# A change to a kernel

A Trainium2 kernel in raw Bass. Each change is traced through the code before it is run; then its result is given, and at the end why.

## The inputs

From the reference program:

~~~python
D_MODEL = 1024
BATCH = 1
SEQ = 512
DEPTH = 2
DEC_BATCH = 8
DEC_SEQ = 16
PAST_LEN = 128
CHUNK = 64
EPS = 1e-6
BRANCHES = 4
A_HEADS = 8
A_KV_HEADS = 2
A_GROUP = A_HEADS // A_KV_HEADS
A_HEAD_DIM = 64
WINDOW = 128
A_WIN_CHUNKS = WINDOW // CHUNK
A_SCALE = A_HEAD_DIM ** -0.5
N_BUCKETS = 32
MAX_DISTANCE = 128
POOL_WINDOWS = (2, 4, 8, 16)
POOL_GROUPS = 4
POOL_GROUP_DIM = 128
POOL_WIDTH = POOL_GROUPS * POOL_GROUP_DIM
POOL_HIST = max(POOL_WINDOWS) - 1
C_HEADS = 8
C_Q_RANK = 256
C_KV_RANK = 128
C_NOPE_DIM = 64
C_ROPE_DIM = 32
C_V_DIM = 64
C_SCALE = (C_NOPE_DIM + C_ROPE_DIM) ** -0.5
ROPE_BASE = 10000.0
Q_BLOCK = 128
CONV_WIDTH = 512
CONV_K = 31
D_FF = -(-8 * D_MODEL // (3 * 256)) * 256
IN_SIZES = (A_HEADS * A_HEAD_DIM, A_KV_HEADS * A_HEAD_DIM, A_KV_HEADS * A_HEAD_DIM, POOL_WIDTH,
            C_Q_RANK, C_KV_RANK, C_ROPE_DIM, 2 * CONV_WIDTH, BRANCHES * D_MODEL)
IN_COLS = sum(IN_SIZES)
kernel_name = 'hybrid_streaming_encoder_step'
~~~

The reference program's inputs, by name, type and shape:

~~~text
x_prompt: float32 [1, 512, 1024]
x_sample: float32 [8, 16, 1024]
cache_mla_ckv: float32 [2, 8, 128, 128]
cache_mla_kpe: float32 [2, 8, 128, 32]
cache_swa_k: float32 [2, 8, 128, 2, 64]
cache_swa_v: float32 [2, 8, 128, 2, 64]
state_pool: float32 [2, 8, 15, 512]
state_conv: float32 [2, 8, 30, 512]
norm_mix: float32 [2, 1024]
norm_ffn: float32 [2, 1024]
norm_final: float32 [1024]
w_in: float32 [2, 1024, 6816]
swa_sinks: float32 [2, 8]
rel_bias: float32 [32, 8]
w_o_a: float32 [2, 512, 1024]
w_pool: float32 [2, 4, 128, 128]
pool_scale: float32 [2, 512]
w_o_b: float32 [2, 512, 1024]
c_q_norm: float32 [2, 256]
w_uq: float32 [2, 256, 768]
c_kv_norm: float32 [2, 128]
w_uk: float32 [2, 128, 512]
w_uv: float32 [2, 128, 512]
w_o_c: float32 [2, 512, 1024]
conv_w: float32 [2, 31, 512]
conv_b: float32 [2, 512]
conv_ln_g: float32 [2, 512]
conv_ln_b: float32 [2, 512]
w_o_d: float32 [2, 512, 1024]
w_out: float32 [2, 1024, 1024]
w_ff_gate: float32 [2, 1024, 2816]
w_ff_up: float32 [2, 1024, 2816]
w_ff_down: float32 [2, 2816, 1024]
~~~

## The kernel

This version passes the check below. Parts that the changes do not touch are left out, as marked.

~~~python
import math
from contextlib import ExitStack
import concourse.bass as bass
import numpy as np
from concourse import mybir
F32 = mybir.dt.float32
F32R = mybir.dt.float32r
ACT = mybir.ActivationFunctionType
ALU = mybir.AluOpType
AX = mybir.AxisListType
P = 128
L = 2
# ... lines 13 to 96 left out
FF_FLOW = (("gate", 0), ("up", 0), ("gate", 1), ("up", 1), ("gate", 2), ("up", 2),
           ("gate", 3), ("downs", (0, 1, 2)), ("up", 3), ("gate", 4), ("up", 4), ("gate", 5), ("up", 5),
           ("gate", 6), ("downs", (3, 4, 5)), ("up", 6), ("gate", 7), ("up", 7), ("gate", 8), ("up", 8),
           ("gate", 9), ("downs", (6, 7, 8)), ("up", 9), ("gate", 10), ("up", 10), ("units", 18, 4))
# ... lines 101 to 103 left out
POOL_OPS = {"gate": (0, 3), "up": (0, 3), "down": (0, 3, 4, 6)}
class Operand:
    def __init__(self, load, start, cols, summed, pool, count, quad):
        self.load, self.start, self.cols, self.summed = load, start, cols, summed
# ... lines 108 to 111 left out
class Quad:
    def __init__(self, kind, n, index, nk, pair=None, out=None, pairs=None):
        self.kind, self.n, self.index, self.nk = kind, n, index, nk
        self.pair, self.out, self.pairs = pair, out, pairs
        self.g = 0
        self.before = self.after = None
def _ff_operands():
    ops, loads, quads, units = [], [], [], []
    pool = dve = 0
    def add(load, start, cols, by_pool, summed=None, quad=None):
# ... lines 122 to 128 left out
        ops.append(Operand(load, start, cols, summed, by_pool, pool if by_pool else dve, quad))
# ... lines 130 to 135 left out
    def quad(q):
        by_pool = range(RING) if q.g == 0 else POOL_OPS[q.kind]
# ... lines 138 to 140 left out
        for i, (load, start, summed) in enumerate(((a, 0, None), (a + 1, HW, F_SUM3), (a, 0, F_SUM2), (a + 1, 0, None),
                                                   (a, HW, F_SUM1), (a + 1, 0, F_SUM4), (a + 1, HW, None))):
            add(load, start, cols, i in by_pool, summed, q)
    q = d = 0
    last = None
    for step in FF_FLOW:
        new = []
        if step[0] in ("gate", "up"):
            new.append(Quad(step[0], len(ops), q, 4, pair=step[1]))
            q += 1
        elif step[0] == "downs":
            for i in range(KT // 2):
                new.append(Quad("down", len(ops) + 7 * i, d, len(step[1]), out=i, pairs=step[1]))
# ... lines 154 to 157 left out
        for v in new:
            v.g, v.before = len(quads), last
            if last is not None:
                last.after = v
# ... lines 162 to 164 left out
FF_OPS, FF_LOADS, FF_QUADS, FF_UNITS, N_POOL, N_DVE, N_PAIRED, N_DOWNS = _ff_operands()
N_QUADS, N_FF_UNITS = len(FF_QUADS), len(FF_UNITS)
GATE_UP = {(v.pair, v.kind): v for v in FF_QUADS if v.kind != "down"}
DOWNS = {(v.pairs, v.out): v for v in FF_QUADS if v.kind == "down"}
USES = FF_G0 + N_FF_UNITS // 2
N_FULL = sum(1 for a in FF_LOADS if a.tiles * a.halves == KT)
N_DOWN3 = sum(1 for a in FF_LOADS if a.halves == 2) - 2 * N_PAIRED
class Signal:
    def __init__(self, sem, per_layer, credit=0):
        self.sem, self.per, self.credit = sem, per_layer, credit
    def at(self, layer, k):
        return layer * self.per + (k + self.credit)
def encoder(nc, io):
    ctx = ExitStack()
    with ctx:
# ... lines 180 to 184 left out
        at = 0
        h_hi, at = sb("h_hi", [P, KT, T], F32R, at)
        h_lo, at = sb("h_lo", [P, KT, T], F32R, at)
# ... lines 188 to 202 left out
        x, at = sb("x", [P, KT, T], F32, at)
        ident, at = sb("ident", [P, P], F32, at)
        ones, at = sb("ones", [P, P], F32, at)
        dup, at = sb("dup", [64, P], F32, at)
        cs, at = sb("cos_sin", [P, T], F32, at)
        bias_p_at = at
        bias_p, at = sb("bias_prompt", [P, 4, P], F32, at)
        bias_s, at = sb("bias_sample", [P, SKEYS], F32, at)
        vec, at = sb("vec", [P, NVEC], F32, at)
        gfin, at = sb("gain_final", [P, KT], F32, at)
        gmix, at = sb("gain_mix", [P, L * KT], F32, at)
        pinv, at = sb("pool_first", [P, 4, 16], F32, at)
        eps, at = sb("eps", [P, 1], F32, at)
        unused, at = sb("unused", [P, 1], F32, at)
        rcol, at = sb("rstd_tokens", [P, T // P], F32, at)
        sg, at = sb("gate", [P, T], F32, at)
        t2a, at = sb("prod0", [P, T], F32, at)
        t2b, at = sb("prod1", [P, T], F32, at)
        t2 = [t2a, t2b]
        sq_at = at
        sq0, at = sb("square0", [P, T], F32, at)
        sq1, at = sb("square1", [P, T], F32, at)
        sq = [sq0, sq1]
        rstd_at = at
        rstd, at = sb("rstd", [P, T], F32, at)
        ff_at = at
        wuq, at = sb("w_uq", [P, 2, NH * P], F32, at)
        wuk, at = sb("w_uk", [P, NH, P], F32, at)
        wuv, at = sb("w_uv", [P, NH * 64], F32, at)
        wpl_at = at
        wpl, at = sb("w_pool", [P, 4, P], F32, at)
        kTs_at = at
        kTs, at = sb("k_sample", [P, NB, SKEYS], F32, at)
        Vs_at = at
        Vs, at = sb("v_sample", [SKEYS, NB, P], F32, at)
        ccT, at = sb("ckv_cache_t", [P, NB, PAST], F32, at)
        cct, at = sb("ckv_cache_tok", [P, NB, P], F32, at)
        kpc, at = sb("kpe_cache", [P, NB, PAST], F32, at)
        ntk, at = sb("ckv_new_tok", [P, NB, P], F32, at)
# ... lines 242 to 310 left out
        gb, fb = [sg, t2a], [t2b, sq1]
# ... lines 312 to 332 left out
        G = [ctx.enter_context(nc.psum_tensor(f"gemm{s}", [P, 2, 512], F32)) for s in range(2)]
# ... lines 334 to 430 left out
        gate_raw = signal("gate_scaled", N_PAIRED)
        gate_sum = signal("gate_sum_scaled", N_PAIRED)
# ... lines 433 to 478 left out
        def ff_operand(n):
            op = FF_OPS[n]
            if op.summed in (None, F_SUM1):
                src = raw[op.load % 4][:, op.start:op.start + op.cols]
            else:
                src = weight_sum(op.quad, op.summed)
# ... lines 485 to 510 left out
        def _(eng):
# ... lines 512 to 520 left out
            for l in range(L):
# ... lines 522 to 560 left out
                    for s in range(2):
                        unit(i * 2 + (A_UNITS + KT + s), s, layer_of(io["ws_proj"], l * M_PAIRS + i * 2 + s), 4 * P)
                def merge_units(first, last):
                    with eng.Fori(first, last) as i:
                        unit(i * 2 + A_UNITS, 0, layer_of(io["ws_gate"], l * M_PAIRS + i), UW)
                        unit(i * 2 + (A_UNITS + 1), 1, layer_of(io["ws_proj"], l * M_PAIRS + i), 4 * P)
                merge_units(KT, KT + 5)
                eng.wait_ge(o_split.sem, o_split.at(l, 8))
                eng.dma_start(wukt[:, :], one("w_ukt")).then_inc(wukt_loaded.sem, 16)
                merge_units(KT + 5, M_PAIRS)
                with eng.Fori(0, KT // 2) as i:
                    for s in range(2):
                        unit(i * 2 + (A_UNITS + 2 * M_PAIRS + s), s,
                             layer_of(io["ws_out"], l * KT + i * 2 + s), UW)
                full, down, last = l * N_FULL, l * N_DOWN3, l * KT
                for r, load in enumerate(FF_LOADS):
                    if r < 2:
                        eng.wait_ge(w_split.sem, w_split.at(l, 2 * UNITS - 2 + 2 * r))
                    elif r < 4:
                        eng.wait_ge(unit_done.sem, unit_done.at(l, UNITS - 1))
                    else:
                        eng.wait_ge(lo_pool.sem, lo_pool.at(l, FF_LOADS[r - 4].pool))
                        if FF_LOADS[r - 4].dve:
                            eng.wait_ge(lo_dve.sem, lo_dve.at(l, FF_LOADS[r - 4].dve))
                    width = load.tiles * load.halves * P
                    if width == UW:
                        dst, src, full = raw[r % 4][:, :], layer_of(io["ws_ff"], full), full + 1
                    elif load.halves == 2:
                        dst = raw[r % 4][:, :].rearrange("p (b c) -> p b c", b=2)[:, :, 0:load.tiles * P]
                        src = layer_of(io["ws_fq"], down).rearrange("p (b c) -> p b c", b=2)
                        down += 1
                    else:
                        dst, src, last = raw[r % 4][:, 0:width], layer_of(io["ws_fd"], last), last + 1
                    eng.dma_start(dst, src).then_inc(ff_loaded[r % 4].sem, 16)
            for out in (hist_out, kv_out, outs):
                eng.wait_ge(out.sem, out.at(L, 0))
            for s in range(2):
                eng.wait_ge(final_out[s], 16 * KT // 2)
        @block.gpsimd
        def _(eng):
            eng.sem_inc(w_split.sem, w_split.credit)
            eng.sem_inc(lo_pool.sem, lo_pool.credit)
            for l in range(L):
                def split(pair, s, width):
                    eng.wait_ge(w_loaded[s].sem, w_loaded[s].at(l, pair * 16 + 16))
                    for part, cols in enumerate(parts(width)):
                        done = unit_done if part else part_done
                        eng.wait_ge(done.sem, done.at(l, pair * 2 + (s - 1)))
                        eng.sem_inc(passed["pool"], 1)
                        eng.tensor_copy(w_hi[s][:, cols], w_raw[s][:, cols]).then_inc(w_high.sem, 1)
                        eng.wait_ge(w_high.sem, w_high.at(l, pair * 4 + (2 * s + part + 1)))
                        eng.tensor_tensor(w_lo[s][:, cols], w_raw[s][:, cols],
                                          w_hi[s][:, cols].bitcast(F32), ALU.subtract).then_inc(w_split.sem, 1)
                def pairs(first, count, w0, w1):
                    with eng.Fori(0, count) as i:
                        split(i + first, 0, w0)
                        split(i + first, 1, w1)
                pairs(0, A_UNITS // 2, UW, UW)
                pairs(A_UNITS // 2, KT // 2, UW, UW)
                pairs(A_UNITS // 2 + KT // 2, KT // 2, 4 * P, 4 * P)
                pairs(A_UNITS // 2 + KT, M_PAIRS - KT, UW, 4 * P)
                pairs(A_UNITS // 2 + M_PAIRS, KT // 2, UW, UW)
                def operand_low(n):
                    if n < len(FF_OPS) and FF_OPS[n].pool:
                        src, hi, lo = ff_operand(n)
                        eng.wait_ge(op_high.sem, op_high.at(l, n + 1))
                        eng.tensor_tensor(lo, src, hi.bitcast(F32), ALU.subtract).then_inc(lo_pool.sem, 1)
                lo_half, hi_half = halves[0][1], halves[1][1]
                def quad(v):
                    gate, pair = v.kind == "gate", v.pair
                    def value(k, t, cols):
                        eng.wait_ge(gate_act.sem, gate_act.at(l, 4 * pair + k))
                        eng.tensor_tensor(gb[t][:, cols], gb[t][:, cols], rstd[:, cols], ALU.mult)\
                           .then_inc(gate_done.sem, 1)
                    def summed(k, t):
                        eng.wait_ge(p_sum.sem, p_sum.at(l, 2 * v.index + k))
                        eng.tensor_tensor(gb[t][:, hi_half], gb[t][:, hi_half], rstd[:, hi_half], ALU.mult)\
                           .then_inc(gate_sum.sem, 1)
                    for i in range(5, 10):
                        operand_low(v.n + i)
# ... lines 641 to 649 stand in the diff
                        value(3, 0, hi_half)
                        value(4, 1, lo_half)
                for n in range(RING):
                    operand_low(n)
                for step in FF_FLOW:
                    if step[0] in ("gate", "up"):
                        quad(GATE_UP[step[1], step[0]])
                    elif step[0] == "downs":
                        for i in range(KT // 2):
                            quad(DOWNS[step[1], i])
                    else:
                        for n in range(FF_UNITS[0] + RING, len(FF_OPS)):
                            operand_low(n)
        @block.tensor
        def _(eng):
            eng.sem_inc(unit_done.sem, unit_done.credit)
            eng.sem_inc(part_done.sem, part_done.credit)
            eng.sem_inc(op_done.sem, op_done.credit)
            eng.wait_ge(first_loaded, 16 * 5)
            eng.matmul(B[7][0:NH, 0:RELW], relb[:, :], hot[:, :], start=True, stop=True).then_inc(rel_product, 1)
            eng.wait_ge(rel_copied, 1)
            def busy(n, bank=7):
                for _ in range(n):
                    eng.matmul(B[bank][:, 0:P], ones[:, :], ones[:, :], start=True, stop=True)
            busy(10, 6)
            def product(l, unit, dst, s, k, kk, hi, lo, first=True, last=True):
                if k in (0, CUT):
                    eng.wait_ge(w_split.sem, w_split.at(l, unit * 2 + (2 if k else 1)))
                wh, wl = w_hi[s][:, k * P:(k + 1) * P], w_lo[s][:, k * P:(k + 1) * P]
                for part, (w, r) in enumerate(((wh, hi), (wh, lo), (wl, hi))):
                    for hf, cols in halves:
                        mm = eng.matmul(dst[:, hf, 0:HALF], w, r[k][:, cols] if r in (xu_hi, xu_lo) else r[:, k, cols],
                                        start=first and k == 0 and part == 0,
                                        stop=last and k == kk - 1 and part == 2)
                if k == CUT - 1:
                    mm.then_inc(part_done.sem, 1)
                if k == kk - 1:
                    mm.then_inc(unit_done.sem, 1)
            def products(l, unit, dst, s, kk, hi, lo, first=True, last=True, ready=None):
                for k in range(kk):
                    if ready:
                        ready(k)
                    product(l, unit, dst, s, k, kk, hi, lo, first, last)
            def layer_norm_sum(l, a):
                eng.wait_ge(sq_added.sem, sq_added.at(l, a * (KT - 1)))
                bank = fill(l, ("nsum", a))
                for j in range(T // P):
                    mm = eng.matmul(bank[:, j:j + 1], ssum[:, j * P:(j + 1) * P], ones[:, 0:1], start=True, stop=True)
                mm.then_inc(side.sem, 1)
            def spread_factor(l, a):
                for g, first, last in spreads:
                    eng.wait_ge(spread_ready.sem, spread_ready.at(l, 2 * a + g + 1))
                    bank = fill(l, ("norm", a, g))
                    eng.matmul(bank[:, 0:(last - first) * P], ones[:, :], t2b[:, first * P:last * P],
                               start=True, stop=True).then_inc(side.sem, 1)
            def fill(l, name):
                _, bank, k = BANK[name]
                eng.wait_ge(b_free[bank].sem, b_free[bank].at(l, k))
                return B[bank]
            for l in range(L):
                def psum(s, use):
                    eng.wait_ge(g_free[s].sem, g_free[s].at(l, 2 * use))
                def h_tile(first):
                    return lambda k: eng.wait_ge(h_ready.sem, h_ready.at(l, first + k + 1))
                for u in range(RAW_UNITS[l]):
                    psum(u % 2, u // 2)
                    for k in range(KT):
                        if u == 0:
                            eng.wait_ge(xu_ready.sem, xu_ready.at(l, k + 1))
                            if l and k == KT // 2:
                                layer_norm_sum(l, 0)
                            if l and k == KT - 1:
                                spread_factor(l, 0)
                        elif l == 0 and u == 2 and k == 0:
                            layer_norm_sum(l, 0)
                        elif l == 0 and u == 2 and k == 3:
                            spread_factor(l, 0)
                        product(l, u, G[u % 2], u % 2, k, KT, xu_hi, xu_lo)
                for u in range(RAW_UNITS[l], 6):
                    psum(u % 2, u // 2)
# ... lines 730 to 1079 left out
                def block_product(v, i, dst, name, fresh):
                    tiles, wh, wl = weights(v.n + i)
                    for k in range(tiles):
                        if v.kind == "down":
# ... lines 1084 to 1095 left out
                def quad(v):
# ... lines 1097 to 1099 left out
                    elif b.kind == "gate":
                        eng.wait_ge(gate_raw.sem, gate_raw.at(l, 2 * b.pair + 1))
                    elif b.kind == "up":
# ... lines 1103 to 1111 left out
                    elif b.kind == "down":
                        eng.wait_ge(x_add.sem, x_add.at(l, 6 * b.index + 1))
                    elif b.kind == "up":
# ... lines 1115 to 1131 left out
                for step in FF_FLOW:
                    if step[0] in ("gate", "up"):
# ... lines 1134 to 1159 left out
        def _(eng):
# ... lines 1161 to 1210 left out
            for l in range(L):
# ... lines 1212 to 1454 left out
                    bank = filled(eng, l, ("Sv", b))
                    eng.activation(oTs[:, :, NQ * b:NQ * b + NQ], heads(bank[:, 0:P]), ACT.Copy)\
                       .then_inc(freed(("Sv", b)), 1)
                def prompt_high(t):
                    if t == 0:
                        evacuated(eng, l, ("Cv", NH - 2))
                        evacuated(eng, l, ("Cv", NH - 1))
                        eng.wait_ge(unit_done.sem, unit_done.at(l, A_UNITS + 2 * KT * BRANCH_C))
                    eng.activation(o_hi[:, t, 0:NP], cout[:, t, 0:NP], ACT.Copy).then_inc(latent_high.sem, 1)
                c_exp(4 * NH, ("Ss", 0), SK)
                for b in range(NB):
                    if b + 1 < NB:
                        c_exp(4 * NH + b + 1, ("Ss", b + 1), SK)
                    if 1 <= b <= 4:
                        prompt_high(b - 1)
                    bank = filled(eng, l, ("St", b))
                    eng.activation(PT[b % 2][:, 0:2 * P], bank[:, 0:2 * P], ACT.Copy).then_inc(freed(("St", b)), 1)
                    if b:
                        s_out(b - 1)
                s_out(NB - 1)
                bank = filled(eng, l, "Su")
                eng.activation(o_hi[:, :, NP:T], bank[:, :].rearrange("p (t q) -> p t q", t=4), ACT.Copy)\
                   .then_inc(latent_high.sem, 1)
                eng.wait_ge(outs.sem, outs.at(l, 16 * 4))
                for s in range(2):
                    with eng.Fori(4 * s, 4 * s + 4) as m:
                        merge_gate(m + 3 * KT)
                        eng.wait_ge(merged.sem, merged.at(l, m + (3 * KT + 1)))
                        eng.activation(m_hi[:, bass.ds(m, 1), :], macc[:, bass.ds(m, 1), :], ACT.Copy)\
                           .then_inc(hi_ready.sem, 1)
                    tiles = slice(4 * s, 4 * s + 4)
                    eng.wait_ge(h_ready.sem, h_ready.at(l, KT + 4 * s + 4))
                    eng.wait_ge(x_parked.sem, x_parked.at(l, 16))
                    eng.dma_start(x[:, tiles, :], io["x_park"][:, tiles, :]).then_inc(x_back[s].sem, 16)
                def x_added(k, p0):
                    eng.wait_ge(g_free[k % 2].sem, g_free[k % 2].at(l, 2 * (p0 + k // 2) + 2))
                def cast(n):
                    op = FF_OPS[n]
                    if n >= RING:
                        eng.wait_ge(op_done.sem, op_done.at(l, n - RING + 1))
                    if op.summed is None:
                        eng.wait_ge(ff_loaded[op.load % 4].sem, ff_loaded[op.load % 4].at(l, 16 * (op.load // 4 + 1)))
                    else:
                        eng.wait_ge(t_made.sem, t_made.at(l, 4 * op.quad.g + op.summed + 1))
                    src, hi, _ = ff_operand(n)
                    eng.activation(hi, src, ACT.Copy).then_inc(op_high.sem, 1)
                lo_half, hi_half = halves[0][1], halves[1][1]
                def copied(src, dst):
                    eng.activation(dst, src, ACT.Copy).then_inc(p_copy.sem, 1)
                def act_hi(k):
                    gain = vec[:, V_GFFN + k:V_GFFN + k + 1]
                    eng.activation(hu_hi[:, k, lo_half], x[:, k, lo_half], ACT.Copy, scale=gain).then_inc(s_high.sem, 1)
                    eng.wait_ge(s_made.sem, s_made.at(l, sum_count(S3, k)))
                    eng.activation(s_hi[S3][:, k, :], s_sum[S3][:, k, :], ACT.Copy, scale=gain).then_inc(s_high.sem, 1)
                def sum_hi(name, k):
                    eng.wait_ge(s_made.sem, s_made.at(l, sum_count(name, k - 4)))
                    eng.activation(s_hi[name][:, k - 4, :], s_sum[name][:, k - 4, :], ACT.Copy).then_inc(s_high.sem, 1)
                sqrt_table()
                for k in range(KT):
                    x_added(k, A_UNITS // 2 + M_PAIRS)
                    if k < 4:
                        square_x(l, 0, k)
                        act_hi(k)
                    else:
                        gain = vec[:, V_GFFN + k:V_GFFN + k + 1]
                        eng.activation(t2b[:, HALF * (k % 2):HALF * (k % 2) + HALF], x[:, k, hi_half], ACT.Copy,
                                       scale=gain).then_inc(a_gained.sem, 1)
                        eng.activation(hu_hi[:, k, :], x[:, k, :], ACT.Copy, scale=gain).then_inc(s_high.sem, 1)
                        if k == KT - 1:
                            eng.wait_ge(op_done.sem, op_done.at(l, FF_QUADS[0].n + 1))
                            copied(QX, QY)
                        sum_hi(S2, k)
                        square_x(l, 0, k)
                        sum_hi(S1, k)
                        sum_hi(S4, k)
                    if k == 6:
                        for n in range(RING - 1):
                            cast(n)
                    elif k == 7:
                        cast(RING - 1)
# ... lines 1535 to 1540 stand in the diff
                def block_high_made(pair, name):
                    if name == A11:
                        eng.wait_ge(up_first.sem, up_first.at(l, pair + 1))
                        src = fb[0][:, lo_half]
                    elif name == A22:
                        eng.wait_ge(up_second.sem, up_second.at(l, pair + 1))
                        src = fb[1][:, hi_half]
                    elif name == A12:
                        eng.wait_ge(ff_value.sem, ff_value.at(l, 2 * pair + 2))
                        src = fb[1][:, lo_half]
                    else:
                        eng.wait_ge(block_sum.sem, block_sum.at(l, block_count(pair, name, SUMS)))
                        src = f_sum_value[pair, name][:, :]
                    eng.activation(f_hi[pair, name][:, :], src, ACT.Copy).then_inc(block_high.sem, 1)
                def quad(v):
                    n, b, gate = v.n, v.before, v.kind == "gate"
                    split = v.kind == "up" and v.pair in SPLIT_PAIRS
                    follows = b is not None and b.kind == "up" and b.pair in SPLIT_PAIRS
                    def done(i):
                        eng.wait_ge(op_done.sem, op_done.at(l, n + i + 1))
                    if b is not None:
# ... lines 1562 to 1567 stand in the diff
                    if b is not None and b.kind == "down":
                        eng.wait_ge(x_add.sem, x_add.at(l, 6 * b.index + 5))
                    elif b is not None and b.kind == "up":
                        eng.wait_ge(ff_value.sem, ff_value.at(l, 2 * b.pair + 1))
                    elif b is not None:
# ... lines 1573 to 1578 stand in the diff
                    elif b is not None and b.kind == "up":
                        eng.wait_ge(ff_value.sem, ff_value.at(l, 2 * b.pair + 2))
                    elif b is not None:
                        eng.wait_ge(gate_raw.sem, gate_raw.at(l, 2 * b.pair + 2))
                    copied(QY, QV)
                    copied(QY, u2)
                    cast(n + 7)
                    done(3)
                    if b is None:
                        factor_tokens(l, 1)
                    cast(n + 8)
                    if follows:
                        for name in (S3, S1, S2, S4):
                            block_high_made(b.pair, name)
                    done(4)
                    copied(QV, u4)
                    if b is None:
                        factor_spread(l, 1)
                    if gate:
                        eng.wait_ge(gate_raw.sem, gate_raw.at(l, 2 * v.pair + 1))
                        silu_block(gb[0][:, lo_half])
                    cast(n + 9)
                    if split:
                        block_high_made(v.pair, A11)
                    done(5)
                    cast(n + 10)
                    if gate:
                        eng.wait_ge(gate_sum.sem, gate_sum.at(l, 2 * v.pair + 1))
                        silu_block(gb[1][:, hi_half])
                    if split:
# ... lines 1609 to 1619 stand in the diff
                u = 0
                for step in FF_FLOW:
                    if step[0] in ("gate", "up"):
                        quad(GATE_UP[step[1], step[0]])
                        continue
                    if step[0] == "downs":
                        for i in range(KT // 2):
                            quad(DOWNS[step[1], i])
                        continue
                    for m in range(KT):
                        for part in range(2):
                            if FF_UNITS[u] + part + RING < len(FF_OPS):
                                cast(FF_UNITS[u] + part + RING)
                        x_added(m, USES - KT // 2)
                        square_x(l, 1, m)
                        if l + 1 < L:
                            x_high(l + 1, m)
                        u += 1
                sqrt_table()
            x_ready(L)
            eng.wait_ge(t_ready.sem, t_ready.at(L, 0))
            row_factor(L, 0)
            for k in range(KT):
                eng.wait_ge(final_t, k + 1)
                eng.dma_start(io["o_y"][k], x[:, k, :]).then_inc(final_out[k % 2], 16)
        @block.vector
        def _(eng):
            for s in range(2):
                eng.sem_inc(g_free[s].sem, 1)
            eng.sem_inc(t_ready.sem, 1)
            eng.sem_inc(h_ready.sem, 1)
            eng.sem_inc(lo_dve.sem, lo_dve.credit)
            eng.sem_inc(x_add.sem, x_add.credit)
            eng.memset(eps[:, :], EPS).then_inc(eps_set, 1)
            eng.wait_ge(rel_product, 1)
            eng.tensor_copy(relv[:, :], B[7][0:NH, 0:RELW]).then_inc(rel_copied, 1)
            def scaled(l, n, name):
                evacuated(eng, l, name(0))
                evacuated(eng, l, name(1))
                eng.reciprocal(rstd[:, :], rstd[:, :]).then_inc(rstd_ready.sem, 1)
                eng.wait_ge(rstd_ready.sem, rstd_ready.at(l, n + 1))
            def factor_spread(l, a):
                evacuated(eng, l, ("norm", a, 0))
                evacuated(eng, l, ("norm", a, 1))
            def row_factor(l, a):
                evacuated(eng, l, ("nsum", a))
                eng.reciprocal(rcol[:, :], rcol[:, :]).then_inc(rstd_ready.sem, 1)
                eng.wait_ge(rstd_ready.sem, rstd_ready.at(l, 4 * a + 1))
                for g, first, last in spreads:
                    n = last - first
                    eng.tensor_tensor(t2b[:, first * P:last * P].rearrange("p (j t) -> p j t", j=n),
                                      ident[:, :].unsqueeze(1).to_broadcast([P, n, P]),
                                      rcol[:, first:last].unsqueeze(2).to_broadcast([P, n, P]), ALU.mult)\
                       .then_inc(spread_ready.sem, 1)
                if a == 0:
                    factor_spread(l, a)
            def h_low(l, k):
                eng.wait_ge(hi_ready.sem, hi_ready.at(l, k + 1))
                eng.tensor_tensor(h_lo[:, k, :], t2[k % 2][:, :], h_hi[:, k, :].bitcast(F32), ALU.subtract)\
                   .then_inc(h_ready.sem, 1)
            def act_sums(l, k):
                def made(name):
                    eng.wait_ge(s_made.sem, s_made.at(l, sum_count(name, k - 4)))
                if k < 4:
                    eng.wait_ge(g_free[k % 2].sem, g_free[k % 2].at(l, 2 * (A_UNITS // 2 + M_PAIRS + k // 2) + 2))
                    eng.tensor_tensor(s_sum[S3][:, k, :], x[:, k, halves[1][1]], x[:, k, halves[0][1]],
                                      ALU.subtract).then_inc(s_made.sem, 1)
                    return
                gain, gain_k = (vec[:, V_GFFN + t:V_GFFN + t + 1] for t in (k - 4, k))
                s1, s2, s4 = (s_sum[name][:, k - 4, :] for name in (S1, S2, S4))
                eng.wait_ge(a_gained.sem, a_gained.at(l, k - 3))
                eng.scalar_tensor_tensor(s1, x[:, k - 4, halves[1][1]], gain, t2b[:, HALF * (k % 2):HALF * (k % 2) + HALF],
                                         ALU.mult, ALU.add).then_inc(s_made.sem, 1)
                made(S1)
                eng.scalar_tensor_tensor(s2, x[:, k - 4, halves[0][1]], gain, s1, ALU.mult, ALU.subtract)\
                   .then_inc(s_made.sem, 1)
                made(S2)
                eng.scalar_tensor_tensor(s4, x[:, k, halves[0][1]], gain_k, s2, ALU.mult, ALU.add)\
                   .then_inc(s_made.sem, 1)
            def act_low(l, k, name):
# ... lines 1700 to 1736 left out
            for l in range(L):
# ... lines 1738 to 1773 left out
                def glu(i):
# ... lines 1775 to 1792 left out
                    g, gate = G[1], gate1 if i == 1 else sg
                    eng.tensor_tensor(cvp[:, i, CH:CH + HALF], gate[:, 0:HALF], g[:, 0, 0:HALF], ALU.mult)\
                       .then_inc(g_free[1].sem, 1)
                    eng.tensor_tensor(cvp[:, i, CH + HALF:CH + NP], gate[:, HALF:NP], g[:, 1, 0:PT1], ALU.mult)
                    eng.tensor_tensor(cvs[:, i, :, CH:CH + NQ], heads(gate[:, NP:T]), heads(g[:, 1, PT1:HALF]), ALU.mult)\
# ... lines 1798 to 2065 left out
                def weight_sums(v, fourth):
# ... lines 2067 to 2070 left out
                    def made(k):
# ... lines 2072 to 2075 left out
                    if fourth:
                        made(2)
# ... lines 2078 to 2085 left out
                    made(1)
                    split_before(2)
                    eng.tensor_tensor(t2_, t3, b11, ALU.subtract).then_inc(t_made.sem, 1)
                    made(2)
# ... lines 2090 to 2117 left out
                lo_half, hi_half = halves[0][1], halves[1][1]
                def summed(src, other, dst):
                    eng.tensor_tensor(dst, src, other, ALU.add).then_inc(p_sum.sem, 1)
                def block_summed(pair, name):
                    value = f_sum_value[pair, name][:, :]
                    other = f_sum_value[pair, S1 if name == S2 else S2][:, :]
                    if name == S3:
                        eng.wait_ge(ff_value.sem, ff_value.at(l, 2 * pair + 1))
                        left, right, op = fb[0][:, hi_half], fb[0][:, lo_half], ALU.subtract
                    elif name == S1:
                        eng.wait_ge(up_second.sem, up_second.at(l, pair + 1))
                        left, right, op = fb[0][:, hi_half], fb[1][:, hi_half], ALU.add
                    elif name == S2:
                        eng.wait_ge(block_sum.sem, block_sum.at(l, block_count(pair, S1, SUMS)))
                        left, right, op = fb[0][:, lo_half], other, ALU.subtract
                    else:
                        eng.wait_ge(block_sum.sem, block_sum.at(l, block_count(pair, S2, SUMS)))
                        eng.wait_ge(ff_value.sem, ff_value.at(l, 2 * pair + 2))
                        left, right, op = fb[1][:, lo_half], other, ALU.add
                    eng.tensor_tensor(value, left, right, op).then_inc(block_sum.sem, 1)
                def block_low(pair, name):
                    src = {A11: fb[0][:, lo_half], A22: fb[1][:, hi_half], A12: fb[1][:, lo_half]}.get(name)
# ... lines 2140 to 2145 left out
                def next_sums(v, fourth):
                    if v.after is not None:
                        weight_sums(v.after, fourth)
                def next_low(v, n):
                    if v.after is not None:
                        operand_low(n)
                def quad(v):
                    n, q, pair, up, b = v.n, v.index, v.pair, v.kind == "up", v.before
                    split = up and pair in SPLIT_PAIRS
                    follows = b is not None and b.kind == "up" and b.pair in SPLIT_PAIRS
# ... lines 2156 to 2170 left out
                    if not up:
                        eng.tensor_tensor(gb[0][:, lo_half], rstd[:, lo_half], QX, ALU.mult).then_inc(gate_raw.sem, 1)
                    else:
# ... lines 2174 to 2176 left out
                        eng.tensor_tensor(fb[0][:, lo_half], gb[0][:, lo_half], QX, ALU.mult).then_inc(up_first.sem, 1)
# ... lines 2178 to 2181 left out
                    summed(corner(v), u4, QW if up else gb[1][:, hi_half])
                    if up:
                        gated(2)
                        eng.wait_ge(p_sum.sem, p_sum.at(l, 2 * q + 1))
                        eng.tensor_tensor(fb[1][:, hi_half], QW, gb[1][:, hi_half], ALU.mult).then_inc(up_second.sem, 1)
# ... lines 2187 to 2193 left out
                    summed(QZ, u2, QZ if up else gb[0][:, hi_half])
                    if up:
                        gated(3)
                        eng.wait_ge(p_sum.sem, p_sum.at(l, 2 * q + 2))
                        eng.tensor_tensor(fb[0][:, hi_half], QZ, gb[0][:, hi_half], ALU.mult).then_inc(ff_value.sem, 1)
                        done(6)
                        gated(4)
                        eng.tensor_tensor(fb[1][:, lo_half], gb[1][:, lo_half], QV, ALU.mult).then_inc(ff_value.sem, 1)
                    else:
                        done(6)
                        eng.tensor_tensor(gb[1][:, lo_half], rstd[:, lo_half], QV, ALU.mult).then_inc(gate_raw.sem, 1)
# ... lines 2205 to 2210 left out
                    elif up:
                        for t in range(2):
                            f_low(2 * pair + t, fb[t][:, :], 2 * pair + t - LAST_TILE)
                def down_quad(v):
# ... lines 2215 to 2225 left out
                    added(QW, m + 1, hi_half)
                    copied(4)
                    added(u2, m, hi_half)
                    done(3)
                    added(QX, m, lo_half)
# ... lines 2231 to 2233 left out
                    added(u4, m + 1, hi_half)
# ... lines 2235 to 2237 left out
                    added(QZ, m, hi_half)
                    next_low(v, n + 11)
                    done(6)
                    added(QV, m + 1, lo_half)
# ... lines 2242 to 2247 left out
                for step in FF_FLOW:
                    if step[0] in ("gate", "up"):
# ... lines 2250 to 2287 left out
def lay_out(d):
# ... lines 2289 to 2298 left out
    qa, ka, va, ub, cq, ckv, kpe, ud, gate = (w[:, :, a:b] for a, b in (
# ... lines 2300 to 2317 left out
    for step in FF_FLOW:
        if step[0] in ("gate", "up"):
            w_t = gate_t if step[0] == "gate" else up_t
# ... lines 2321 to 2343 left out
    out = {
        "x": xs.reshape(T, KT, P).transpose(2, 1, 0),
        "ws_in": np.stack([u[n] for n in UNIT_ORDER], 1).reshape(L * A_UNITS, P, UW),
        "ws_gate": cat([tiles(gate[:, :, DM * g:DM * g + DM]) for g in order], 1).reshape(L * M_PAIRS, P, UW),
# ... lines 2348 to 2374 left out
def kernel(**inputs):
# ... lines 2376 to 2379 left out
    io = {k: nc.dram_tensor(f"in_{k}", v.shape, F32, kind="ExternalInput").ap() for k, v in arrays.items()}
    for k, shape in OUTPUTS.items():
        io[k] = nc.dram_tensor(k, shape, F32, kind="ExternalOutput").ap()
    io["rel_scr"] = nc.dram_tensor("rel_scr", (NH, CHUNK, RELW), F32, kind="Internal").ap()
    io["x_park"] = nc.dram_tensor("x_park", (P, KT, T), F32, kind="Internal").ap()
# ... lines 2385 to 2399 left out
~~~

## The check

Each version is built for the chip and then run in the instruction-level simulator with its race detector on. The run must end, and the outputs must be finite and agree with the reference within bounds. A version can fail by a data race, a semaphore race, a deadlock, NaN or inf, wrong values, a read of memory that it has not written, or a refusal by the build. The simulator fills memory that was never written with NaN and refuses most reads of bytes that still belong to an earlier tile. The race detector takes semaphore waits and drains, with what follows from them, as order. Queue order serves between TensorE's matmuls and transposes, except in the row-tile case below; on another engine it does not order a compute instruction's write after an earlier compute instruction's read, whatever the distance. It also counts as data races, when nothing orders them, two engines on one PSUM bank and 32-partition quadrant, reads included; two matmuls from different row tiles of one tiling mode into one bank and quadrant; and two Pool instructions in which different Q7 cores both read or both write the same 16 partitions, the cores being counted from each operand's start partition. A wait on an engine's compute instruction covers its earlier compute instructions. Most reads of SBUF or PSUM bytes last written under another tensor's name are refused, padding included.

## Change 1, to the kernel above

~~~diff
--- before.py
+++ after.py
@@ -641,9 +641,9 @@
                     if gate:
                         value(1, 0, lo_half)
                         summed(1, 1)
+                        summed(2, 0)
                     operand_low(v.n + 10)
                     if gate:
-                        summed(2, 0)
                         value(2, 1, hi_half)
                     operand_low(v.n + 11)
                     if gate:
@@ -1535,6 +1535,10 @@
                 eng.wait_ge(ln_scaled.sem, ln_scaled.at(l, 4))
                 def silu_block(value):
                     eng.activation(value, value, ACT.Silu).then_inc(gate_act.sem, 1)
+                def last_silu(pair, t):
+                    made = gate_raw if t else gate_sum
+                    eng.wait_ge(made.sem, made.at(l, 2 * pair + 2))
+                    silu_block(gb[t][:, lo_half if t else hi_half])
                 def f_high(t, src, slot):
                     eng.wait_ge(ff_value.sem, ff_value.at(l, t + 1))
                     eng.activation(f_slot(slot)[0], src, ACT.Copy).then_inc(ff_high.sem, 1)
@@ -1562,6 +1566,8 @@
                         done(0)
                         copied(QX, QY)
                     cast(n + 5)
+                    if v.kind == "up" and b.kind == "gate":
+                        last_silu(v.pair, 0)
                     if follows:
                         block_high_made(b.pair, A12)
                     done(1)
@@ -1573,6 +1579,8 @@
                         eng.wait_ge(p_sum.sem, p_sum.at(l, 2 * b.index + 2))
                     copied(corner(v), QZ)
                     cast(n + 6)
+                    if v.kind == "up" and b.kind == "gate":
+                        last_silu(v.pair, 1)
                     done(2)
                     if b is not None and b.kind == "down":
                         eng.wait_ge(x_add.sem, x_add.at(l, 6 * b.index + 6))
@@ -1609,11 +1617,9 @@
                         block_high_made(v.pair, A22)
                     done(6)
                     cast(n + 11)
-                    if gate:
-                        eng.wait_ge(gate_sum.sem, gate_sum.at(l, 2 * v.pair + 2))
-                        silu_block(gb[0][:, hi_half])
-                        eng.wait_ge(gate_raw.sem, gate_raw.at(l, 2 * v.pair + 2))
-                        silu_block(gb[1][:, lo_half])
+                    if gate and v.after.kind == "down":
+                        last_silu(v.pair, 0)
+                        last_silu(v.pair, 1)
                     if v.kind == "up" and not split:
                         for t in range(2):
                             f_high(2 * v.pair + t, fb[t][:, :], 2 * v.pair + t - LAST_TILE)
~~~

### Trace

1. The diff, hunk by hunk.
   - Pool `quad`: `summed(2, 0)` moves from after `operand_low(v.n + 10)` to before it. It touches `gb[0][:, hi_half]`, `p_sum`, `gate_sum`, `lo_pool`.
   - Scalar: new helper `last_silu(pair, t)`, which waits for `gate_sum` (t=0) or `gate_raw` (t=1) at 2*pair+2 and applies Silu to `gb[0][:, hi_half]` or `gb[1][:, lo_half]`, incrementing `gate_act`.
   - Scalar `quad`: in an "up" quad preceded by a gate, `last_silu(v.pair, 0)` after `cast(n + 5)`.
   - The same with t=1 after `cast(n + 6)`.
   - The tail of the gate quad: the two Silus stay there only if `v.after.kind == "down"`.

2. Which gates defer? `FF_FLOW` gives gate 0, up 0, gate 1, up 1, gate 2, up 2, gate 3, downs, up 3, and so on. Gates 3, 6 and 9 are followed by downs, so they keep the Silus at their tail. Gates 0, 1, 2, 4, 5, 7, 8 and 10 are followed directly by the up of the same pair. The up 3 quad has `b.kind == "down"`, so it does not repeat them. Each gate gets exactly two late Silus, once. Every gate has an `after`, gate 10's being up 10, so `v.after.kind` does not fail. The new tests read `b.kind` only after `v.kind == "up"`, and every up has a predecessor. Per-layer counts stay right.

3. Order of `gate_act`. Per gate, the Silus are: `gb[0]` lo (1), `gb[1]` hi (2), `gb[0]` hi (3), `gb[1]` lo (4). After the change the order is the same, with 3 and 4 later. Pool's `value(k)` waits for 4*pair+k: 1 lo of 0, 2 hi of 1, 3 hi of 0, 4 lo of 1. The mapping holds for pair 0 (1..4) and pair 10 (41..44).

4. Order of Pool's `gate_sum`. `summed(1, 1)` makes 2*pair+1 and `summed(2, 0)` makes 2*pair+2; both still come in that order. The waits are `p_sum` 2*v.index+1 and +2, where index is the gate/up count. Vector makes the second through `summed(QZ, u2, ... gb[0][:, hi_half])`. Nothing writes `gb[0][:, hi_half]` between that and Pool's multiply.

5. Does Pool now block in a cycle? For a gate, Pool waits for `p_sum` 2 before `operand_low(n+10)`. Vector's second sum stands after its `done(...)` waits and needs `u2`, copied by Scalar after `done(2)`, and QZ. The Vector code between the sums is partly left out; the printed order is QX scaling, corner sum, then QZ/u2 sum, then `done(6)`. So the second sum precedes `done(6)`, and lies after whatever product completes QZ. If QZ needs product 5, i.e. operand n+5, that operand's low part was made earlier. Scalar's `cast(n + 10)` stands after `done(5)`. Operand n+10 is needed by the product four after n+6, so the sum does not depend on Pool's later work unless it needs operand n+10. `down_quad` adds QZ after `done(3)` and before `done(6)`; its uses of QZ thus end by product 5. Within one quad, products are n..n+6, so low n+10 is not needed. That cycle closes.

6. What does Pool's `value(1, 0, lo_half)` need? Silu 1 sits after `done(4)` and `gate_raw` 2*pair+1; that is unaffected.

7. Pool after the change at a deferring gate: `operand_low(n+10)`, `value(2)`, `operand_low(n+11)`, then `value(3)` and `value(4)`. Afterwards Pool enters the up quad with `operand_low(n'+5)`, where n' = n+7, i.e. operand n+12. `value(3)` waits for the Silu after Scalar's `cast(n'+5)`; `value(4)` for the Silu after `cast(n'+6)` = n+13. Pool therefore makes no low part of n+12 or later until Scalar has passed `done(1)` of the up quad and cast n+13. Scalar's `cast(n'+5)` waits for `op_done` of n'+5-RING+1, and `cast(n'+6)` for one more.

8. Do those waits need Pool operands not yet made? `done(0)` of the up quad needs product n'=n+7 and `done(1)` needs n'+1=n+8, both with low parts already through Pool (lows up to n+11 precede `value(3)`). `RING` is not printed, but `cast(n + 5)` comes after `done(0)`, which waits for n+1; the ring rule n+5-RING+1 ≤ n+1 fits RING = 5. Then `cast(n + 6)` needs n+2, met by `done(1)`. Low parts suffice.

9. The casts themselves: n'+5 and n'+6 need `t_made` if summed or `ff_loaded` if not. Operand n'+5 is index 5 of the up quad's successor minus two: indices 5 and 6 of seven are `(a + 1, 0, F_SUM4)` and `(a + 1, HW, None)` of the up quad. F_SUM4 comes from `weight_sums(v.after, fourth)`, run by Vector in the gate quad or at the up quad. The raw loads wait for `lo_pool` of `FF_LOADS[r - 4].pool`, the lows of an earlier load set; those of the load four back are long made. For F_SUM4, Vector in the gate must have run `made(...)` waits; the gate's Vector waits include `op_done`, casts and copies, and none is on Silu 3 or 4.

10. Does Scalar reach the Silu points? In the up quad, are there waits before `done(0)`? The diff context prints `done(0)`, `copied(QX, QY)`, `cast(n + 5)`. After Silu 3, `done(1)`, then a wait before `copied(corner(v), QZ)`: for a gate predecessor it is `p_sum` 2*b.index+2. With b a gate, that is Vector's second sum of the gate, already made. No dependence on `value(3)` there.

11. TensorE and Vector in the up quad: before writing QX, QY and so on, TensorE waits for `gate_raw` of the gate, not for `gate_act`. Vector's first use of Pool's values in the up quad is the multiply by `gb[0][:, lo_half]` (value 1), then `gated(2)`, `gated(3)`, `gated(4)`. `gated(3)` comes after `p_sum` inputs QZ and u2. Value 3 needs only Silu 3, cast and `done(0)`; value 4 needs `done(1)`, which is independent of Vector's `gated`. But `op_done` n'+1 needs the PSUM slot freed by Vector's gate work, made without `gated`.

12. Pool's lateness: the up quad's product i needs low n'+i; n'+5 = n+12 is next on Pool, after `value(4)`. TensorE reaches n'+4 without it, so `done(0)` and `done(1)` both complete. No cycle.

13. Data hazards of `gb`. Silu 3 writes `gb[0][:, hi_half]` after `gate_sum` 2*pair+2, which covers Pool's multiply, itself after Vector's sum. Silu 4 waits for `gate_raw` 2*pair+2, Vector's write to `gb[1][:, lo_half]`. Pool reads after `gate_act`. Vector reads after `gated`. The next gate's Vector writes to `gb` follow its own reads on the same queue; the waits that order them are partly left out, but neither read nor write moved, and Vector's `gated` waits still cover Pool and Scalar.

14. Does something rely on Scalar's later signals for having finished Silu 3 and 4? Vector overwrites `gb[0]` in the next gate, after `gated(3)` and `gated(4)` were waited. `gate_done` increments follow the Silus by Pool's waits, so order carries. `rstd` is read by Pool's multiplications; it is rewritten only at the next norm, after all gates.

15. A removed implication: Scalar formerly observed `gate_sum` and `gate_raw` 2*pair+2 before the up quad's `copied(QX, QY)`. That copy reads QX and writes QY; its ordering rested on `gate_raw` too. QY was read in the gate quad by Scalar's own `copied(QY, QV)` and `copied(QY, u2)`, with Scalar then waiting for `done(3)`. TensorE finished with QY before `done(0)` of the next quad, by its in-order completion. Does Vector read QY in the gate? The printed Vector lines read QX, u4, corner, QZ, u2 and QV. For `copied(corner(v), QZ)`, the wait on `p_sum` 2*b.index+2 covers QZ and the corner. For `copied(QY, QV)`, the printed `gate_raw` 2*b.pair+2 wait follows `done(2)` and covers Vector's read of QV. For u2, Vector's second sum precedes that `gate_raw` increment, so it is covered. u4 was read by the first sum, covered as well.

16. PSUM banks: Silu touches SBUF (`sg`, `t2a`) only. Activation in place in SBUF is the form the kernel already uses. QX in `copied(QX, QY)` is ordered behind `done(0)`, which itself follows TensorE's wait on `gate_raw` 2*b.pair+1.

17. The riskiest new access is Silu 4 inside the up quad, with Pool stalled at `value(4)` meanwhile. It closes because lows through n+11 are issued before `value(3)` and Scalar needs only `done(1)` of operand n+8. The counts and buffer orders hold on the printed lines, with the residual doubt in the left-out Vector and TensorE lines. The forecast is that the version passes.

Verdict before the run: it passes the check (chance of passing: 80 in 100).

### Result

The version passed the check. It also gave the right result on a Trainium2 chip.

## Why change 1 passed

A near version deadlocked:

~~~text
DeadlockException: Deadlock detected!
simulate(): machine quiescent with 18 timeline(s) still parked — deadlock:
  core 0 I-1529: parked on SemWait { wait: SyncWait { sync_type: semaphore, id: 210, ant_name: Some("gate_silu"), wait_mode: sem_ge_imm, wait_value: Some(15), wait_reg: None }, receive_overhead_ns: 35 }
  core 0 I-17873: parked on SemWait { wait: SyncWait { sync_type: semaphore, id: 204, ant_name: Some("operand_multiplied"), wait_mode: sem_ge_imm, wait_value: Some(57), wait_reg: None }, receive_overhead_ns: 4 }
[cut]
~~~

From that version to this one:

~~~diff
--- before.py
+++ after.py
@@ -1536,4 +1536,8 @@
                 def silu_block(value):
                     eng.activation(value, value, ACT.Silu).then_inc(gate_act.sem, 1)
+                def last_silu(pair, t):
+                    made = gate_raw if t else gate_sum
+                    eng.wait_ge(made.sem, made.at(l, 2 * pair + 2))
+                    silu_block(gb[t][:, lo_half if t else hi_half])
                 def f_high(t, src, slot):
                     eng.wait_ge(ff_value.sem, ff_value.at(l, t + 1))
@@ -1563,7 +1567,6 @@
                         copied(QX, QY)
                     cast(n + 5)
-                    if v.kind == "up":
-                        eng.wait_ge(gate_sum.sem, gate_sum.at(l, 2 * v.pair + 2))
-                        silu_block(gb[0][:, hi_half])
+                    if v.kind == "up" and b.kind == "gate":
+                        last_silu(v.pair, 0)
                     if follows:
                         block_high_made(b.pair, A12)
@@ -1577,7 +1580,6 @@
                     copied(corner(v), QZ)
                     cast(n + 6)
-                    if v.kind == "up":
-                        eng.wait_ge(gate_raw.sem, gate_raw.at(l, 2 * v.pair + 2))
-                        silu_block(gb[1][:, lo_half])
+                    if v.kind == "up" and b.kind == "gate":
+                        last_silu(v.pair, 1)
                     done(2)
                     if b is not None and b.kind == "down":
@@ -1616,4 +1618,7 @@
                     done(6)
                     cast(n + 11)
+                    if gate and v.after.kind == "down":
+                        last_silu(v.pair, 0)
+                        last_silu(v.pair, 1)
                     if v.kind == "up" and not split:
                         for t in range(2):
~~~

The easiest break is at gates 3, 6 and 9, where `FF_FLOW` puts a `("downs", ...)` step before the up of the same pair. Pool's `value(3, 0, hi_half)` waits on `gate_act` for the third Silu before Pool goes on to any low part past n+11. `if gate and v.after.kind == "down":` keeps that Silu at the gate's own tail.

The near version deferred it for every gate. Gate 3 is the seventh quad, n = 42. Pool had lows through n+11 = 53. The down quad holds 49 to 55, and `POOL_OPS` for a down is `(0, 3, 4, 6)`, so 55 is the first low missing. TensorE cannot finish it, so Scalar never gets through the four downs to up 3.

The message fits: `gate_silu` is awaited at 15 = 4*3+3. The wait on `operand_multiplied` at 57 likely sits at this same stop; its credit is not printed.

When the up follows directly, `POOL_OPS["up"]` is `(0, 3)`, so Pool owes only n+7 and n+10. Both precede `value(3, 0, hi_half)`, so Scalar reaches both Silus.

The rule comes from the code: a consumer blocked on a late signal must already have issued everything the producer needs to reach it.

The trace in hindsight. The forecast was right. Steps 2, 7, 8 and 12 decided it: only gates followed directly by their up defer, and Pool's lows already suffice.

One clause of step 12 is false: "n'+5 = n+12 is next on Pool". Index 5 is not in `POOL_OPS["up"]`, `(0, 3)`; Pool's next own low is n+14 where another quad follows the up. Step 9 is false: "index 5 of the up quad's successor minus two"; n'+5 is index 5 of the up quad itself. Step 8 is false in saying that both low parts went through Pool: n+8 is index 1 of the up quad, which is not in `POOL_OPS["up"]` either, so its low is not Pool's. None of these alters the conclusion.

Step 8 inferred `RING` = 5, and steps 5, 11 and 13 rested partly on left-out Vector and TensorE lines. The pass settles those doubts for this version in the simulator; the chip's right result is separate evidence.

To carry over. When work is moved from the end of one block into a later block, check in the flow table what may stand between them, and whether a queue that waits for that work still owes operands to those blocks.
